# A change to a kernel

A Trainium2 kernel in raw Bass. Each change is traced through the code before it is run; then its result is given, and at the end why.

## The inputs

From the reference program:

~~~python
D_MODEL = 1024
BATCH = 1
SEQ = 512
DEPTH = 1
CHUNK = 64
CONV_CH = 512
CONV_WIDTH = 31
N_HEADS = 8
HEAD_DIM = 64
N_KV = 2
ATTN_W = N_HEADS * HEAD_DIM
IDX_HEADS = 8
IDX_DIM = 32
TOPK_MAX = 256
Q_BLOCK = 128
REL_BUCKETS = 32
REL_MAX_DIST = 128
N_GROUPS = 4
EXPERTS_PER_GROUP = 8
N_EXPERTS = N_GROUPS * EXPERTS_PER_GROUP
EXPERT_FF = 256
TOP_IN_GROUP = 2
EPS = 1e-6
SPLITS = (2 * CONV_CH, ATTN_W, N_KV * HEAD_DIM, N_KV * HEAD_DIM,
          IDX_HEADS * IDX_DIM, IDX_DIM, IDX_HEADS, D_MODEL, D_MODEL)
IN_COLS = 2 * CONV_CH + ATTN_W + 2 * N_KV * HEAD_DIM + IDX_HEADS * IDX_DIM + IDX_DIM + IDX_HEADS + 2 * D_MODEL
kernel_name = "hybrid_conv_dsa_hmoe_block"
_drawn_inputs = setup_inputs
def setup_inputs(seed: int = 0) -> dict:
    key = jax.random.key(seed)
    ks = jax.random.split(key, 24)
    nrm = lambda k, shape, scale: jax.random.normal(k, shape, jnp.float32) * scale
    D = D_MODEL
    return {
        "x": nrm(ks[0], (BATCH, SEQ, D), 1.0),
        "g_mix": 1.0 + nrm(ks[1], (DEPTH, D), 0.01),
        "w_in": nrm(ks[2], (DEPTH, D, IN_COLS), D ** -0.5),
        "conv_w": nrm(ks[3], (DEPTH, CONV_WIDTH, CONV_CH), CONV_WIDTH ** -0.5),
        "conv_b": nrm(ks[4], (DEPTH, CONV_CH), 0.01),
        "conv_ln_g": 1.0 + nrm(ks[5], (DEPTH, CONV_CH), 0.01),
        "conv_ln_b": nrm(ks[6], (DEPTH, CONV_CH), 0.01),
        "w_conv_out": nrm(ks[7], (DEPTH, CONV_CH, D), CONV_CH ** -0.5),
        "w_attn_out": nrm(ks[8], (DEPTH, ATTN_W, D), ATTN_W ** -0.5),
        "w_out": nrm(ks[9], (DEPTH, D, D), D ** -0.5),
        "rel_bias": nrm(ks[10], (REL_BUCKETS, N_HEADS), 0.5),
        "g_ffn": 1.0 + nrm(ks[11], (DEPTH, D), 0.01),
        "w_group_router": nrm(ks[12], (DEPTH, D, N_GROUPS), D ** -0.5),
        "b_group_router": nrm(ks[13], (DEPTH, N_GROUPS), 0.01),
        "w_expert_router": nrm(ks[14], (DEPTH, N_GROUPS, D, EXPERTS_PER_GROUP), D ** -0.5),
        "b_expert_router": nrm(ks[15], (DEPTH, N_GROUPS, EXPERTS_PER_GROUP), 0.01),
        "w_e_gate": nrm(ks[16], (DEPTH, N_EXPERTS, D, EXPERT_FF), D ** -0.5),
        "w_e_up": nrm(ks[17], (DEPTH, N_EXPERTS, D, EXPERT_FF), D ** -0.5),
        "w_e_down": nrm(ks[18], (DEPTH, N_EXPERTS, EXPERT_FF, D), EXPERT_FF ** -0.5),
        "g_final": 1.0 + nrm(ks[19], (D,), 0.01),
    }
def setup_inputs(seed=0):
    import zlib
    import numpy as np
    out = dict(_drawn_inputs(seed))
    spreads = {}
    factors = {'conv_ln_g': 16.42,
     'conv_ln_b': 15.753,
     'b_group_router': 23.119,
     'b_expert_router': 15.564,
     'g_final': 32.144,
     'g_mix': 3.13,
     'conv_b': 2.685,
     'g_ffn': 5.189}
    for name, (base, spread) in spreads.items():
        noise = np.random.default_rng([zlib.crc32(name.encode()), seed]).standard_normal(out[name].shape)
        drawn = base * np.exp(spread * noise) if base else spread * noise
        out[name] = __import__('jax').numpy.asarray(drawn.astype(out[name].dtype))
    for name, factor in factors.items():
        out[name] = (out[name] * factor).astype(out[name].dtype)
    return out
~~~

## The kernel

This version passes the check below. Parts that the changes do not touch are left out, as marked.

~~~python
from contextlib import ExitStack
import numpy as np
import concourse.bass as bass
from concourse import mybir
F32 = mybir.dt.float32
BF16 = mybir.dt.bfloat16
F32R = mybir.dt.float32r
I32 = mybir.dt.int32
U32 = mybir.dt.uint32
ALU = mybir.AluOpType
ACT = mybir.ActivationFunctionType
AX = mybir.AxisListType.X
P = 128
BANK = 512
# ... lines 15 to 31 left out
def descending(ap):
    (part, (step, n)) = ap.ap
    return bass.AP(ap.tensor, ap.offset + step * (n - 1), [part, [-step, n]])
# ... lines 35 to 38 left out
def build(nc, x, g_mix, w_in, conv_w, conv_b, conv_ln_g, conv_ln_b, w_conv_out, w_attn_out, w_out,
          rel_bias, g_ffn, w_gr, b_gr, w_er, b_er, w_e_gate, w_e_up, w_e_down, g_final, out):
    _, T, D = x.shape
    TB = T // P
# ... lines 43 to 50 left out
    NE = NG * EG
    FF = w_e_gate.shape[3]
    SLOTS = 32
    PAIRS = NE // 2
    RING = 4
    SETS = 3
    MAXT = 48
    LATE = 4
    assert PAIRS + (2 * T - PAIRS) // SLOTS < MAXT
# ... lines 60 to 70 left out
    with ExitStack() as ctx:
        def sb(name, shape, dt=F32):
            return ctx.enter_context(nc.sbuf_tensor(name, shape, dt))
        def sem(name):
            return ctx.enter_context(nc.semaphore(name))
        bank = [ctx.enter_context(nc.psum_tensor(f"bank{i}", [P, BANK], F32)) for i in range(8)]
# ... lines 77 to 130 left out
        xTs = kTf[:, 0:BANK].rearrange("p (k n) -> p k n", k=KD // 2)
# ... lines 132 to 140 left out
        before = sb("before", [P, P], BF16)
        iota = sb("iota", [P, 2 * MAXT])
# ... lines 143 to 167 left out
        gluf = glu[:, :, :].rearrange("p c n -> p (c n)")
        cut = [0]
        def piece(words):
            cut[0] += words
            return gluf[:, cut[0] - words:cut[0]]
        lg = piece(TB * LW).rearrange("p (b n) -> p b n", b=TB)
        gw = piece(12 * TB * EG).rearrange("p (u b n) -> p u b n", u=12, b=TB)
        gs = piece(16 * TB).rearrange("p (u b) -> p u b", u=16)
        e4 = piece(TB * NE).rearrange("p (b g e) -> p b g e", b=TB, g=NG)
        Mf = piece(2 * TB * NE).rearrange("p (c b e) -> p c b e", c=2, b=TB)
        Mb = mask[:, 768:832].bitcast(BF16).rearrange("p (b e) -> p b e", b=TB)
        Mpre = mask[:, 832:896].bitcast(BF16).rearrange("p (b e) -> p b e", b=TB)
        Mtot = mask[:, 896:912].bitcast(BF16)
        big = piece(4 * TB * NE).rearrange("p (u c b e) -> p u c b e", u=2, c=2, b=TB)
        rk = sb("rk", [P, 6, PAIRS])
        key_add, place_of, pair_id = rk[:, 0, :], rk[:, 1, :], rk[:, 2, :]
        order = sb("order", [P, PAIRS], I32)
        cnt = sb("cnt", [P, NE])
        cnti = sb("cnti", [P, NE], I32)
        nseg = sb("nseg", [P, PAIRS])
        tend = sb("tend", [P, PAIRS])
        hib = sb("hib", [P, NE])
        tab = sb("tab", [P, PAIRS + 2], I32)
        posc = sb("posc", [P, 2 * TB])
        hic = sb("hic", [P, 2 * TB])
        posi = sb("posi", [P, 2 * TB], I32)
        loi = sb("loi", [P, 2 * TB], I32)
        segi = sb("segi", [P, 2 * TB], I32)
        hi = sb("hi", [P, 2 * TB])
        ohhi = gluf[:, cut[0] - 768:cut[0]].rearrange("p (c n) -> p c n", c=2 * TB)
        sq = [gluf[:, o:o + PAIRS * PAIRS].rearrange("p (a b) -> p a b", a=PAIRS)
              for o in (cut[0] - 512, cut[0] - 256, cut[0])]
        ohlo = mask[:, 0:128].bitcast(BF16).rearrange("p (c n) -> p c n", c=2 * TB)
        ohv = ys[:, 2:4, :].rearrange("p k n -> p (k n)")[:, 0:768].bitcast(BF16).rearrange("p (c u n) -> p c u n", c=2 * TB, u=2)
        place = [gluf[:, o:o + BANK] for o in (2 * BANK, 3 * BANK)]
        no_rows = gluf[:, 0:BANK]
        diag = mask[:, 0:P]
        col_code = mask[:, P:2 * P]
        col_hit = gluf[:, BANK:2 * BANK].rearrange("p (b n) -> p b n", b=TB)
        col_w = [r.rearrange("p (b n) -> p b n", b=TB) for r in (mask[:, 2 * P:6 * P], gluf[:, 3 * BANK:4 * BANK])]
# ... lines 208 to 219 stand in the diff
        wts = sb("wts", [P, 2, TB])
        ld_x = [sem(f"ld_x{b}") for b in range(TB)]
        ld_rows = sem("ld_rows")
        ld_gmix = sem("ld_gmix")
        ld_relb = sem("ld_relb")
        ld_win = [sem("ld_win0"), sem("ld_win1")]
        ld_small = sem("ld_small")
        ld_wco = sem("ld_wco")
        ld_wao = sem("ld_wao")
        ld_wout = [sem("ld_wout0"), sem("ld_wout1")]
        ld_router = sem("ld_router")
        ld_gbc = sem("ld_gbc")
        st_bias = sem("st_bias")
        ld_bias = sem("ld_bias")
        st_h2 = sem("st_h2")
        ld_gu = [sem(f"ld_gu{i}") for i in range(SETS)]
        ld_dn = [sem(f"ld_dn{i}") for i in range(SETS)]
        gathered = [sem(f"gathered{u}") for u in range(RING)]
        scattered = [sem(f"scattered{u}") for u in range(RING)]
        ld_y = [[sem(f"ld_y{b}{c}") for c in range(2)] for b in range(TB)]
        st_out = sem("st_out")
        zeroed = sem("zeroed")
        names = """consts_ready ss_done var_ready rstd_ready h_ready cv_mm cv_ev xt_mm hhi_ready hlo_ready
            g_ready w_hi w_lo unit_mm unit_ev index_lo glu_done conv_step vt_mm vt_ev ix_mm ix_relu ix_acc
            mask_ready conv_ready ln_mm yc_ready sq_ready lnvar_ready lnstd_ready diag_ready z_ready silu_ready s_hi s_lo
            qk_mm lg_done nm_ready ex_done ri_ready p_ready pt_mm pt_ev pv_mm ot_ev o_hi o_lo gate_ready branch_ev
            merged m_hi m_lo wo_mm wo_ev h2_ready x2_mm x2_ev wr_ready
            rt_mm exp_in exp_out m_ready rank_mm oh_ready tab_mm tab_ready gu_half gu_mm silu_g hid_ready
            hidT_mm hidT_ev y_mm yev_a xg_mm xtev_a xtev_v idx_copy y_add hits_ready first_mm diagw_ready late_half col_ready late_ready place_mm place_ev late_mm late_add o_ready dve_chain pool_chain
            ys_free rows_ready xg_ready sidx_copy conv_pool order_ready""".split()
        S = {n: sem(n) for n in names}
        block = ctx.enter_context(nc.Block())
        pair_col = [c * P for c in (14, 12, 8, 10, 0, 2, 4, 6)] + [GATE0 + D + 2 * P * i for i in range(4)] \
            + [GATE0 + 2 * P * i for i in range(4)]
        assert QI0 == 14 * P
        NPROJ = 1 + 2 * len(pair_col)
        AO0, CO0, WO0 = NPROJ, NPROJ + KD, NPROJ + 2 * KD
        WO1 = WO0 + KD // 2
        NUNIT = WO0 + KD
        FREE0 = 20
# ... lines 260 to 280 left out
        assert sorted(place_rank) == list(range(PAIRS))
# ... lines 282 to 292 left out
        late_banks = (3, 4, 5, 6, 7, 0, 1, 2)
        def y_row(b, c):
            return yrow[:, 2 * ((b + 2) % TB) + c, :]
        w_in2 = w_in[0].rearrange("(p k) n -> p k n", k=KD)
        @block.sync
        def _(sp):
# ... lines 299 to 301 left out
            for p in range(len(pair_col)):
# ... lines 303 to 324 left out
                if p == 5:
                    sp.wait_ge(st_bias, 16)
                    sp.wait_ge(S["xt_mm"], 2 * TB)
                    sp.dma_start(bias, bass.AP(bias_dram.tensor, 0, [[1, P], [640, H], [1, T]]))\
# ... lines 329 to 334 left out
            for hf, before_ in ((0, CO0), (1, WO0)):
                sp.wait_ge(S["w_lo"], before_)
                sp.dma_start(wout[hf], wo_in[:, :, hf * BANK:(hf + 1) * BANK]).then_inc(ld_wout[hf], 16)
            sp.wait_ge(S["o_lo"], CC)
            sp.dma_start(g_ffn_bc, g_ffn.to_broadcast([P, D])).then_inc(ld_gbc, 16)
            def load_expert(slot, pair, e, half):
                rows = slice(half * (D // 2), (half + 1) * (D // 2))
                for m, w in enumerate((w_e_gate, w_e_up)):
                    sp.dma_start(w_gu[slot][:, e, m, half, :, :],
                                 w[0, bass.ds(pair * 2 + e, 1), rows, :].rearrange("a (p k) f -> p (a k) f", k=KD // 2))\
# ... lines 345 to 348 left out
            def load_down(slot, pair):
                for e in range(2):
                    sp.dma_start(w_dn[slot][:, e, :, :],
                                 w_e_down[0, bass.ds(pair * 2 + e, 1)].rearrange("a (j p) n -> p (a j) n", j=2))\
# ... lines 353 to 379 left out
            early = sp.value_load(tab[0:1, PAIRS + 1:PAIRS + 2], min_val=PAIRS - LATE, max_val=MAXT - 1 - LATE)
            def load_rows():
                sp.wait_ge(S["y_mm"], sp.value_load(tab[0:1, PAIRS - 2:PAIRS - 1], min_val=1, max_val=MAXT))
                for n in range(RING):
                    sp.wait_ge(scattered[n], ((early + (RING - 1 - n)) // RING) * 16)
                sp.wait_ge(zeroed, 16 * LATE)
                for b in range(TB):
                    for c in range(2):
                        sp.dma_start(y_row(b, c), y_dram[c * T + b * P:c * T + (b + 1) * P, :])\
                            .then_inc(ld_y[b][c], 16)
            for n in range(SETS, PAIRS):
                slot = n % SETS
                pair = sp.value_load(order[0:1, n:n + 1], min_val=0, max_val=PAIRS - 1)
                used = sp.value_load(tab[0:1, n - SETS + 1:n - SETS + 2], min_val=1, max_val=MAXT)
# ... lines 394 to 397 left out
                if n == PAIRS - 1:
# ... lines 399 to 405 left out
            for n in range(RING):
                sp.wait_ge(scattered[n], ((early + LATE + (RING - 1 - n)) // RING) * 16)
            for n in range(2):
                sp.wait_ge(S["o_ready"], TB + n)
                sp.dma_start(out[0, (TB - 1) * P:T, n * BANK:(n + 1) * BANK],
                             xr[:, TB - 1, n * BANK:(n + 1) * BANK]).then_inc(st_out, 16)
            sp.wait_ge(st_out, 16 * (TB + 1))
        @block.gpsimd
        def _(pool):
            g = nc.gpsimd
            done = [0]
            def link(ins):
                done[0] += 1
                ins.then_inc(S["pool_chain"], 1)
                pool.wait_ge(S["pool_chain"], done[0])
            for name in ("hid_ready", "hidT_mm", "hidT_ev", "yev_a") + ("ys_free",) * RING:
# ... lines 422 to 439 left out
            g.iota(iota[:], pattern=[[1, 2 * MAXT]], base=0, channel_multiplier=0, allow_small_or_imprecise_dtypes=True)
            g.iota(part1[:], pattern=[[1, 1]], base=1, channel_multiplier=1, allow_small_or_imprecise_dtypes=True)
            g.iota(blkcode[:], pattern=[[T, 2], [P, TB]], base=0, channel_multiplier=0,
                   allow_small_or_imprecise_dtypes=True)
            g.iota(half_tiles[:], pattern=[[0, PAIRS], [MAXT, 2]], base=0, channel_multiplier=0,
# ... lines 445 to 448 left out
            g.iota(rev[:], pattern=[[-1, EG]], base=EG, channel_multiplier=0, allow_small_or_imprecise_dtypes=True)
# ... lines 450 to 452 left out
            def split_lo(u):
                pool.wait_ge(S["w_hi"], u + 1)
                g.tensor_tensor(unit_part(u, 1), unit_raw(u), unit_part(u, 0).bitcast(F32), ALU.subtract)\
# ... lines 456 to 480 left out
            g.iota(pair_id, pattern=[[1, PAIRS // NG], [PAIRS // NG, NG]], base=0, channel_multiplier=0,
                   allow_small_or_imprecise_dtypes=True)
            link(g.iota(key_add, pattern=[[-1, PAIRS]], base=PAIRS - 1, channel_multiplier=0,
# ... lines 484 to 502 left out
            tiles = pool.value_load(tab[0:1, PAIRS:PAIRS + 1], min_val=PAIRS, max_val=MAXT - 1)
            pool.wait_ge(S["tab_ready"], 2)
            def gather(t, u):
                g.tensor_copy(gi1[:, u:u + 1], gidx[:, bass.ds(t, 1)] if not isinstance(t, int) else gidx[:, t:t + 1])\
# ... lines 507 to 509 left out
                g.indirect_dma_start(out=ring[:, u, :], out_offset=None, in_=h2_halves,
                                     in_offset=bass.IndirectOffsetOnAxis(ap=gi1[:, u:u + 1], axis=0),
# ... lines 512 to 520 left out
            for u in range(LATE):
                g.indirect_dma_start(out=y_halves,
                                     out_offset=bass.IndirectOffsetOnAxis(ap=late_si[:, u:u + 1], axis=0),
                                     in_=no_rows, in_offset=None,
                                     bounds_check=last_row, oob_is_err=False).then_inc(zeroed, 16)
            with pool.Fori(0, MAXT // RING) as i:
                for q in range(RING):
                    t = RING * i + q
                    with pool.If(t < tiles):
# ... lines 530 to 543 left out
                        g.tensor_copy(si1[:, q:q + 1], sidx[:, bass.ds(t, 1)]).then_inc(S["sidx_copy"], 1)
                        pool.wait_ge(S["sidx_copy"], t + 1)
                        pool.wait_ge(S["yev_a"], t + 2)
                        hold(5)
                        g.indirect_dma_start(out=y_halves,
                                             out_offset=bass.IndirectOffsetOnAxis(ap=si1[:, q:q + 1], axis=0),
# ... lines 550 to 556 left out
        def _(pe):
            mm = nc.tensor.matmul
# ... lines 559 to 578 left out
            def products(out_, a_parts, b_parts, start, stop):
                turns = ((0, 0), (0, 1), (1, 0))
                for x_, (p, q) in enumerate(turns):
                    last = mm(out_, a_parts[p], b_parts[q], start=start and x_ == 0, stop=stop and x_ == 2)
# ... lines 583 to 632 left out
            def logits(i, heads):
# ... lines 634 to 637 left out
                elif b:
                    pe.wait_ge(S["mask_ready"], b)
                for r in heads:
# ... lines 641 to 644 left out
                    mm(bank[2 + r % 3][:, 0:n], ident_b[:], mask_b[:, MOFF[b]:MOFF[b] + n], start=True, stop=False)
                for r in heads:
                    h = 4 * gr + r
                    lo = HEAD_DIM * (h % 2)
                    mm(bank[2 + r % 3][:, 0:n], qT[lo:lo + HEAD_DIM, h // 2, b * P:(b + 1) * P],
# ... lines 650 to 666 left out
            def heads_out(i):
# ... lines 668 to 671 left out
                for s in range(b + 1):
                    for par in range(2):
                        lo = HEAD_DIM * par
                        last = mm(bank[7][lo:lo + HEAD_DIM, 0:2 * P],
# ... lines 676 to 696 left out
            def channel_mean():
                pe.wait_ge(S["conv_ready"], 1)
                pe.wait_ge(S["conv_pool"], POOL_TAPS)
                for c in range(CC):
                    last = mm(bank[6][:], ones[:], yv[:, c, :], start=(c == 0), stop=(c == CC - 1))
                last.then_inc(S["ln_mm"], 1)
            def channel_variance():
                pe.wait_ge(S["sq_ready"], CC)
                for b in range(TB):
                    for c in range(CC):
                        last = mm(bank[7][:, b:b + 1], sT[:, c, b * P:(b + 1) * P], ones[:, 0:1],
                                  start=(c == 0), stop=(c == CC - 1))
                last.then_inc(S["ln_mm"], 1)
            def spread_rstd():
                pe.wait_ge(S["diag_ready"], 1)
                mm(bank[7][:], ones[:], score, start=True, stop=True).then_inc(S["ln_mm"], 1)
# ... lines 713 to 767 left out
            def router_logits(b, hf):
                turn = x2_turns.index((b, hf))
                pe.wait_ge(S["x2_ev"], turn + 1)
                for k in range(4 * hf, 4 * hf + 4):
                    last = mm(bank[1][:, b * LW:(b + 1) * LW], x2_T(turn)[:, (k - 4 * hf) * P:(k - 4 * hf + 1) * P], wr[:, k, :],
# ... lines 773 to 794 left out
                        transpose_x2(TB - 1, 1)
                    router_logits(b, hf)
            def keep_warm(n):
                for _ in range(n):
                    mm(bank[5][:], ones_b[:], mask_b[:, 0:BANK], start=True, stop=True)
            keep_warm(22)
            pe.wait_ge(S["m_ready"], 1)
            pe.wait_ge(S["wo_ev"], 2 * TB)
            flat = lambda a: a[:, :, :].rearrange("p b e -> p (b e)")
            mm(bank[2][:, 0:TB * NE], before[:], flat(Mb), start=True, stop=False)
            mm(bank[2][:, 0:TB * NE], ones_b[:], flat(Mpre), start=False, stop=True)
            mm(bank[3][:, 0:NE], ones_b[:], Mtot, start=True, stop=True).then_inc(S["rank_mm"], 1)
            pe.wait_ge(S["hits_ready"], 1)
            pe.wait_ge(S["h2_ready"], TB)
            for b in range(TB):
                for c in range(4):
                    e, half = divmod(c, 2)
                    last = mm(bank[5][32 * c:32 * c + 32, :], first_hit[:, b, e, :],
                              h2row[:, b, half * BANK:(half + 1) * BANK], start=(b == 0), stop=(b == TB - 1))
            last.then_inc(S["first_mm"], 1)
            def transpose_tile(t):
                pe.wait_ge(S["xg_ready"], t + 1)
                view = xg.rearrange("p (q k) -> p k q", k=KD // 2)
                for k in range(KD // 2):
                    last = tr(bank[6 + k // 2][:, k % 2 * P:(k % 2 + 1) * P], view[:, k, :], ident[:])
                    if k % 2:
                        last.then_inc(S["xg_mm"], 1)
            pe.wait_ge(S["x2_ev"], 2 * TB)
            transpose_tile(0)
            keep_warm(26)
            def table_products():
                pe.wait_ge(S["oh_ready"], 1)
                for cc in range(2 * TB):
                    for c in range(4):
                        last = mm(bank[4][32 * c:32 * c + 32, 0:2 * MAXT], ohlo[:, cc, :],
                                  ohv[:, cc, :, c // 2 * MAXT:(c // 2 + 1) * MAXT], start=(cc == 0),
                                  stop=(cc == 2 * TB - 1))
                last.then_inc(S["tab_mm"], 1)
            def late_rows(stack, k):
                b, n = late_turns[k]
                last = mm(bank[late_banks[k]][:], place[stack][:, b * P:(b + 1) * P], late[stack][:, n, :],
# ... lines 836 to 841 stand in the diff
                end = pe.value_load(tab[0:1, n + 1:n + 2] if isinstance(n, int) else tab[0:1, bass.ds(n + 1, 1)],
                                    min_val=1, max_val=MAXT - 1)
                if isinstance(n, int) and n == 0:
                    table_products()
# ... lines 846 to 852 stand in the diff
                    pe.wait_ge(S["xtev_a"], t + 1)
                    pe.wait_ge(S["xtev_v"], t + 1)
                    pe.wait_ge(S["hid_ready"], t + 1)
                    for half in range(2):
                        for k in range(KD // 2):
                            for c in range(4):
                                e, j = divmod(c, 2)
                                at_ = 64 * e + 32 * half
                                last = mm(bank[0][32 * c:32 * c + 32, 0:FF], xTs[:, k, at_:at_ + 32],
                                          w_gu[slot][:, e, :, half, k, j * P:(j + 1) * P],
                                          start=(half == 0 and k == 0), stop=(half == 1 and k == KD // 2 - 1))
                        if half == 0:
                            last.then_inc(S["gu_half"], 1)
                    last.then_inc(S["gu_mm"], 1)
                    transpose_tile(t + 1)
                    pe.wait_ge(S["hid_ready"], t + 2)
                    pe.wait_ge(S["hidT_ev"], t + 1)
                    tr(bank[1][:, 0:P], hid, ident[:]).then_inc(S["hidT_mm"], 1)
                    if last_pair:
                        pe.wait_ge(S["xtev_a"], t + 2)
                        pe.wait_ge(S["xtev_v"], t + 2)
                        for k in range(3, 6):
                            late_rows(0, k)
                    pe.wait_ge(S["hidT_ev"], t + 2)
                    pe.wait_ge(S["yev_a"], t + 1)
                    if last_pair:
                        late_rows(0, 6)
                    pe.wait_ge(ld_dn[slot], 32 * turn + 32)
                    for j in range(2):
                        for c in range(4):
                            e, n = divmod(c, 2)
                            at_ = 64 * e + 32 * j
                            last = mm(bank[2][32 * c:32 * c + 32, :], hidT[:, at_:at_ + 32],
# ... lines 886 to 891 stand in the diff
            with pe.Fori(1, PAIRS // SETS - 1) as i:
                for slot in range(SETS):
                    pair_tiles(SETS * i + slot, slot, i)
            pe.wait_ge(S["col_ready"], 2)
            for stack in range(2):
# ... lines 897 to 920 stand in the diff
            act.dma_start(gmix, g_mix.to_broadcast([P, D])).then_inc(ld_gmix, 16)
            def split_hi(u):
                if u == 0:
                    act.wait_ge(ld_small, 16)
                elif u < AO0:
                    p = (u - 1) // 2
                    act.wait_ge(ld_win[p % 2], 16 * (p // 2) + 16)
                elif u < CO0:
                    act.wait_ge(ld_wao, 16)
                elif u < WO0:
                    act.wait_ge(ld_wco, 16)
                else:
                    act.wait_ge(ld_wout[(u - WO0) // 4], 16)
                if u >= WO1:
                    act.wait_ge(S["unit_mm"], CO0 if u < WO1 + 2 else WO0)
                elif u >= 2:
                    act.wait_ge(S["unit_mm"], u - 1)
                a(unit_part(u, 0), unit_raw(u), ACT.Copy).then_inc(S["w_hi"], 1)
            def unit_out(u):
                act.wait_ge(S["unit_mm"], u + 1)
                src = bank[u % 2]
                if u == 0:
                    for i in range(4):
                        a(ki_part[32 * i:32 * i + 32, 0, :], src[0:ID, :], ACT.Copy)
                    last = a(wiT, src[ID:ID + IH, :], ACT.Copy)
                elif u < 3:
                    last = a(qi_part[:, 0, u - 1, :], src[:], ACT.Copy)
                elif u == 3:
                    for gr in range(2):
                        for lo in range(2):
                            last = a(kT[64 * lo:64 * lo + 64, gr, :], src[64 * gr:64 * gr + 64, :], ACT.Copy)
                elif u == 4:
                    last = a(vT, src[:], ACT.Copy)
                elif u < 9:
                    last = a(qT[:, u - 5, :], src[:], ACT.Copy, scale=HEAD_DIM ** -0.5)
                elif u < 13:
                    last = a(glu[:, u - 9, PAD:PAD + T], src[:], ACT.Copy)
                elif u < 17:
                    last = a(sig[:, u - 13, :], src[:], ACT.Sigmoid)
                elif u < 25:
                    last = a(gB[:, u - 17, :], src[:], ACT.Copy)
# ... lines 962 to 1136 left out
            x2_out(3)
            x2_square(1)
            x2_out(4)
            x2_out(5)
            x2_square(2)
            x2_out(6)
            x2_square(3)
            act.wait_ge(S["exp_in"], 1)
            a(gw[:, 1, :, 0:NG], gw[:, 0, :, 0:NG], ACT.Exp).then_inc(S["exp_out"], 1)
            act.wait_ge(S["exp_in"], 2)
            a(gs[:, 8, :], gs[:, 7, :], ACT.Exp).then_inc(S["exp_out"], 1)
            def rows_T(t):
                act.wait_ge(S["xg_mm"], 2 * t + 1)
                a(xTs[:, 0:2, :].rearrange("p k n -> p (k n)"), bank[6][:, 0:2 * P], ACT.Copy).then_inc(S["xtev_a"], 1)
            act.wait_ge(S["first_mm"], 1)
            a(xg, bank[5][:], ACT.Copy).then_inc(S["xg_ready"], 1)
            rows_T(0)
            act.wait_ge(S["xg_mm"], 2)
            a(xTs[:, 2:4, :].rearrange("p k n -> p (k n)"), bank[7][:, 0:2 * P], ACT.Copy).then_inc(S["xtev_v"], 1)
            act.wait_ge(S["tab_ready"], 1)
            early = act.value_load(tab[0:1, PAIRS + 1:PAIRS + 2], min_val=PAIRS - LATE, max_val=MAXT - 1 - LATE)
            def hidden_gate(t):
                act.wait_ge(S["gu_mm"], t + 1)
                act.wait_ge(S["hid_ready"], t + 1)
                a(sil, bank[0][:, 0:P], ACT.Silu).then_inc(S["silu_g"], 1)
                rows_T(t + 1)
                act.wait_ge(S["y_mm"], t + 1)
            with act.Fori(0, early) as t:
                hidden_gate(t)
                act.wait_ge(S["ys_free"], t + 1)
                a(ys[:, t % RING, :], bank[2][:], ACT.Copy).then_inc(S["yev_a"], 1)
            act.wait_ge(S["col_ready"], 1)
            a(diag, ident[:], ACT.Copy, scale=wts[:, 1, TB - 1:TB]).then_inc(S["diagw_ready"], 1)
            act.wait_ge(zeroed, 16 * LATE)
            for u in range(LATE):
                if u < 2:
                    act.wait_ge(S["place_mm"], u + 1)
                    a(place[u], bank[5 - u][:], ACT.Copy).then_inc(S["place_ev"], 1)
                hidden_gate(early + u)
                for n in range(2):
                    for e in range(2):
# ... lines 1178 to 1184 stand in the diff
            for b in range(TB - 1):
                act.wait_ge(S["late_add"], 2 * b + 2)
                a(junk[:, b * D:(b + 1) * D], xr[:, b, :], ACT.Square, accum_out=ss[:, 2, b:b + 1]).then_inc(S["ss_done"], 1)
            for n in range(2):
                act.wait_ge(S["late_add"], 2 * TB - 1 + n)
                a(junk[:, (TB - 1) * D + n * BANK:(TB - 1) * D + (n + 1) * BANK], xr[:, TB - 1, n * BANK:(n + 1) * BANK],
                  ACT.Square, accum_out=ss[:, 2, TB - 1:TB] if n else m8[:, 0:1]).then_inc(S["ss_done"], 1)
        @block.vector
        def _(dve):
            v = nc.vector
            done = [0]
            def link(ins):
                done[0] += 1
                ins.then_inc(S["dve_chain"], 1)
                dve.wait_ge(S["dve_chain"], done[0])
            def mean_square(which, b):
                dve.wait_ge(S["ss_done"], TB * which + b + 1)
                v.tensor_scalar(ss[:, which, b:b + 1], ss[:, which, b:b + 1], 1.0 / D, EPS, ALU.mult, ALU.add)\
                    .then_inc(S["var_ready"], 1)
            dve.wait_ge(ld_gmix, 16)
            def h_low(n):
                dve.wait_ge(S["hhi_ready"], n + 1)
                b, kh = n // 2, n % 2
                at_ = (slice(None), slice(4 * kh, 4 * kh + 4), slice(b * P, (b + 1) * P))
                v.tensor_tensor(h_lo[at_], bank[4 + n % 4][:].rearrange("p (k n) -> p k n", k=4),
                                h_hi[at_].bitcast(F32), ALU.subtract).then_inc(S["hlo_ready"], 1)
            mean_square(0, 0)
            for b in range(TB):
                if b + 1 < TB:
                    mean_square(0, b + 1)
                dve.wait_ge(S["rstd_ready"], b + 1)
                v.scalar_tensor_tensor(hrow[:, b, :], xr[:, b, :], rs[:, 0, b:b + 1], gmix, ALU.mult, ALU.mult)\
                    .then_inc(S["h_ready"], 1)
                if b >= 2:
                    h_low(2 * b - 4)
                    h_low(2 * b - 3)
            for n in range(2 * TB - 4, 2 * TB):
                h_low(n)
            dve.wait_ge(ld_relb, 16)
            dve.wait_ge(S["consts_ready"], 1)
            for lo, hi_, k in bucket_runs(-(P - 1), T - 1):
# ... lines 1226 to 1228 left out
            for i in range(4):
                last = v.tensor_tensor(ki_part[32 * i:32 * i + 32, 1, :], bank[0][0:ID, :],
                                       ki_part[0:ID, 0, :].bitcast(F32), ALU.subtract)
            last.then_inc(S["index_lo"], 1)
            for j in range(2):
                dve.wait_ge(S["unit_ev"], 2 + j)
                v.tensor_tensor(qi_part[:, 1, j, :], bank[1 - j][:], qi_part[:, 0, j, :].bitcast(F32), ALU.subtract)\
# ... lines 1236 to 1317 left out
            def attn_low(gr):
                for c in range(2 * gr, 2 * gr + 2):
                    dve.wait_ge(S["o_hi"], c + 1)
                    v.tensor_tensor(o_part[:, 1, c, :], oT[:, c, :], o_part[:, 0, c, :].bitcast(F32), ALU.subtract)\
# ... lines 1322 to 1364 left out
            for c in range(CC):
                dve.wait_ge(S["s_hi"], c + 1)
                v.tensor_tensor(s_part[:, 1, c, :], sT[:, c, :], s_part[:, 0, c, :].bitcast(F32), ALU.subtract)\
# ... lines 1368 to 1370 left out
            def merged_low(n):
                dve.wait_ge(S["m_hi"], n + 1)
                v.tensor_tensor(m_lo[:, n, :], gA[:, n, :], m_hi[:, n, :].bitcast(F32), ALU.subtract)\
# ... lines 1374 to 1391 left out
            def residual(hf, b):
                v.tensor_tensor(xr[:, b, hf * BANK:(hf + 1) * BANK], xr[:, b, hf * BANK:(hf + 1) * BANK],
# ... lines 1394 to 1414 left out
            def first_max(val, d, mxo, eqw, one, n):
                link(v.tensor_reduce(mxo, val, AX, ALU.max))
                link(v.tensor_tensor(d, val, spread(mxo, 2, n), ALU.subtract))
# ... lines 1418 to 1429 left out
            v.tensor_tensor(gs[:, 7, :], gs[:, 3, :], gs[:, 2, :], ALU.subtract).then_inc(S["exp_in"], 1)
# ... lines 1431 to 1444 left out
            v.tensor_tensor(first_hit.rearrange("p b e n -> p (b e) n"), spread(iota[:, 1:SLOTS + 1], 1, 2 * TB),
# ... lines 1446 to 1452 left out
            v.memset(tab[:, 0:1], 0)
            dve.wait_ge(S["consts_ready"], 3)
            key, rank, at_place = rk[:, 3, :], rk[:, 4, :], rk[:, 5, :]
            link(v.scalar_tensor_tensor(key, nseg[:], float(PAIRS), key_add, ALU.mult, ALU.add))
            link(v.tensor_tensor(sq[0], spread(key, 1, PAIRS), spread(key, 2, PAIRS), ALU.is_gt))
            link(v.tensor_reduce(rank, sq[0], AX, ALU.add))
            link(v.tensor_tensor(sq[1], spread(rank, 1, PAIRS), spread(place_of, 2, PAIRS), ALU.is_equal))
            v.tensor_tensor(sq[0], sq[1], spread(nseg[:], 1, PAIRS), ALU.mult)
            link(v.tensor_tensor(sq[2], sq[1], spread(pair_id, 1, PAIRS), ALU.mult))
            link(v.tensor_reduce(at_place, sq[0], AX, ALU.add))
            link(v.tensor_reduce(key, sq[2], AX, ALU.add))
            link(v.tensor_tensor_scan(tend[:], ones[:, 0:PAIRS], at_place, 0.0, ALU.mult, ALU.add))
            v.tensor_scalar(tab[:, PAIRS + 1:PAIRS + 2], tend[:, PAIRS - 1:PAIRS], -float(LATE), None, ALU.add)
            v.tensor_copy(tab[:, 1:PAIRS + 1], tend[:]).then_inc(S["tab_ready"], 1)
            v.tensor_copy(order[:], key).then_inc(S["order_ready"], 1)
            link(v.tensor_tensor(at_place, tend[:], at_place, ALU.subtract))
            link(v.tensor_tensor(sq[0], sq[1].rearrange("p a b -> p b a"),
                                 spread(at_place, 1, PAIRS), ALU.mult))
# ... lines 1471 to 1476 left out
            for c in range(2):
                v.tensor_tensor(big[:, 0, c, :, :], Mf[:, c, :, :], ranks, ALU.mult)
                last = v.tensor_tensor(big[:, 1, c, :, :], Mf[:, c, :, :], spread(hib[:], 1, TB), ALU.mult)
            link(last)
            v.tensor_reduce(hic[:], big[:, 1, :, :, :].rearrange("p c b e -> p (c b) e"), AX, ALU.add)
            link(v.tensor_reduce(posc[:], big[:, 0, :, :, :].rearrange("p c b e -> p (c b) e"), AX, ALU.add))
            link(v.tensor_copy(posi[:], posc[:]))
            v.tensor_scalar(loi[:], posi[:], SLOTS - 1, None, ALU.bitwise_and)
            link(v.tensor_scalar(segi[:], posi[:], 5, None, ALU.arith_shift_right))
            v.tensor_tensor(hi[:], segi[:], hic[:], ALU.add)
            link(v.tensor_copy(posc[:], loi[:]))
            v.tensor_tensor(ohlo, spread(iota[:, 0:SLOTS], 1, 2 * TB), spread(posc[:], 2, SLOTS), ALU.is_equal)
            link(v.tensor_tensor(ohhi, spread(iota[:], 1, 2 * TB), spread(hi[:], 2, 2 * MAXT), ALU.is_equal))
            v.tensor_scalar(ohv[:, :, 0, :], ohhi, part1[:], None, ALU.mult)
            v.tensor_tensor(ohv[:, :, 1, :], ohhi, spread(blkcode[:], 2, 2 * MAXT), ALU.mult).then_inc(S["oh_ready"], 1)
            v.memset(gidx[:, MAXT:MAXT + RING + 1], BIG_ROW)
            dve.wait_ge(S["tab_mm"], 1)
            v.tensor_copy(dst[:], bank[4][:, MAXT:2 * MAXT])
            link(v.tensor_scalar(inv[:], bank[4][:, 0:MAXT], 0.0, float(BIG_ROW), ALU.is_equal, ALU.mult))
            link(v.scalar_tensor_tensor(dst[:], bank[4][:, 0:MAXT], -1.0, dst[:],
                                        ALU.add, ALU.add))
            v.tensor_scalar(inv[:], inv[:], part_half[:], None, ALU.add)
            link(v.tensor_scalar(dsti[:], dst[:], 0.0, None, ALU.max))
            link(v.tensor_scalar(toki[:], dsti[:], T - 1, None, ALU.bitwise_and))
            v.scalar_tensor_tensor(sidx[:], dsti[:], 2.0, inv[:], ALU.mult, ALU.add)
            v.scalar_tensor_tensor(gidx[:, 0:MAXT], toki[:], 2.0, inv[:], ALU.mult, ALU.add)\
                .then_inc(S["tab_ready"], 1)
            dve.wait_ge(S["exp_out"], 2)
            link(v.tensor_reduce(gs[:, 4, :], gw[:, 1, :, 0:NG], AX, ALU.add))
            link(v.tensor_scalar(gs[:, 5, :], gs[:, 8, :], 1.0, None, ALU.add))
            link(v.tensor_tensor(gs[:, 6, :], gs[:, 4, :], gs[:, 5, :], ALU.mult))
            link(v.reciprocal(wts[:, 0, :], gs[:, 6, :]))
            link(v.tensor_tensor(wts[:, 1, :], wts[:, 0, :], gs[:, 8, :], ALU.mult))
            early = dve.value_load(tab[0:1, PAIRS + 1:PAIRS + 2], min_val=PAIRS - LATE, max_val=MAXT - 1 - LATE)
            v.tensor_copy(late_si[:], sidx[:, bass.ds(early, LATE)])
            for u in range(2):
                for e in range(2):
                    v.tensor_scalar(col_code[:, 64 * u + 32 * e:64 * u + 32 * e + 32], iota[:, 0:SLOTS],
                                    float(SLOTS * (MAXT * e + u)), None, ALU.add)
            link(v.tensor_scalar(hic[:], hi[:], tend[:, PAIRS - 1:PAIRS], float(LATE), ALU.subtract, ALU.add))
# ... lines 1517 to 1522 stand in the diff
                if stack:
                    link(v.tensor_scalar(hic[:], hic[:], -2.0 * SLOTS, None, ALU.add))
                for c in range(2):
                    link(v.tensor_tensor(col_hit, spread(col_code, 1, TB), spread(hic[:, c * TB:(c + 1) * TB], 2, P),
                                         ALU.is_equal))
                    link(v.tensor_tensor(col_hit if c else w, col_hit, spread(wts[:, c, :], 2, P), ALU.mult))
                v.tensor_tensor(w, w, col_hit, ALU.add).then_inc(S["col_ready"], 1)
            def rows_T(t):
                dve.wait_ge(S["xg_mm"], 2 * t + 2)
                v.tensor_copy(xTs[:, 2:4, :].rearrange("p k n -> p (k n)"), bank[7][:, 0:2 * P])\
                    .then_inc(S["xtev_v"], 1)
            dve.wait_ge(S["tab_ready"], 2)
            def next_rows(t):
                dve.wait_ge(S["rows_ready"], t + 1)
                v.tensor_copy(xg, ring[:, (t + 1) % RING, :]).then_inc(S["xg_ready"], 1)
            def hidden(t):
                dve.wait_ge(S["silu_g"], t + 1)
                dve.wait_ge(S["hidT_mm"], t + 1)
                v.tensor_tensor(hid, sil, bank[0][:, P:2 * P], ALU.mult).then_inc(S["hid_ready"], 1)
                rows_T(t + 1)
                dve.wait_ge(S["hidT_mm"], t + 2)
                v.tensor_copy(hidT, bank[1][:, 0:P]).then_inc(S["hidT_ev"], 1)
            for t in range(6):
                next_rows(t)
                hidden(t)
                if t in (3, 5):
                    late_columns((t - 3) // 2)
            with dve.Fori(6, early + LATE - 1) as t:
                next_rows(t)
                hidden(t)
            def add_row(b, c):
                dve.wait_ge(ld_y[b][c], 16)
                v.scalar_tensor_tensor(xr[:, b, :], y_row(b, c), wts[:, c, b:b + 1],
                                       xr[:, b, :], ALU.mult, ALU.add).then_inc(S["y_add"], 1)
# ... lines 1557 to 1563 stand in the diff
                dve.wait_ge(S["rstd_ready"], 2 * TB + b + 1)
# ... lines 1565 to 1570 stand in the diff
                add_row(b, c)
            hidden(early + LATE - 1)
            for b, c in rows_in[3:]:
                add_row(b, c)
            for k in range(4):
                add_late(k)
            mean_square(2, 0)
            add_late(4)
            dve.wait_ge(ld_gbc, 32)
            scale_out(0, whole)
            add_late(5)
            mean_square(2, 1)
            add_late(6)
            add_late(7)
            scale_out(1, whole)
            mean_square(2, 2)
            scale_out(2, whole)
            dve.wait_ge(S["ss_done"], 3 * TB)
            link(v.tensor_scalar(m8[:, 0:1], m8[:, 0:1], 1.0 / D, EPS, ALU.mult, ALU.add))
            dve.wait_ge(S["ss_done"], 3 * TB + 1)
            v.tensor_scalar(ss[:, 2, TB - 1:TB], ss[:, 2, TB - 1:TB], 1.0 / D, m8[:, 0:1], ALU.mult, ALU.add)\
                .then_inc(S["var_ready"], 1)
            for cols in halves:
                scale_out(3, cols)
_INS = ["x", "g_mix", "w_in", "conv_w", "conv_b", "conv_ln_g", "conv_ln_b", "w_conv_out", "w_attn_out", "w_out",
        "rel_bias", "g_ffn", "w_group_router", "b_group_router", "w_expert_router", "b_expert_router",
        "w_e_gate", "w_e_up", "w_e_down", "g_final"]
def kernel(**inputs):
    import concourse.bacc as bacc
    from concourse.bass_utils import run_bass_kernel_spmd
    nc = bacc.Bacc("TRN2", target_bir_lowering=False, num_devices=1)
    arrays, args = {}, []
    for name in _INS:
        a = np.ascontiguousarray(inputs[name])
        arrays[f"in_{name}"] = a
        args.append(nc.dram_tensor(f"in_{name}", a.shape, mybir.dt.from_np(a.dtype), kind="ExternalInput").ap())
    shape = tuple(inputs["x"].shape)
    args.append(nc.dram_tensor("out_0", shape, F32, kind="ExternalOutput").ap())
    build(nc, *args)
    r = run_bass_kernel_spmd(nc, [arrays], core_ids=[0])
    return r.results[0]["out_0"]
~~~

## The check

Each version is built for the chip and then run in the instruction-level simulator with its race detector on. The run must end, and the outputs must be finite and agree with the reference within bounds. A version can fail by a data race, a semaphore race, a deadlock, NaN or inf, wrong values, a read of memory that it has not written, or a refusal by the build. The simulator fills memory that was never written with NaN and refuses most reads of bytes that still belong to an earlier tile.

## Change 1, to the kernel above

~~~diff
--- before.py
+++ after.py
@@ -208,12 +208,15 @@
         first_hit = kTf[:, BANK:BANK + 2 * TB * SLOTS].rearrange("p (b e n) -> p b e n", b=TB, e=2)
         late = [r.rearrange("p (n f) -> p n f", n=2) for r in (gluf[:, 0:D], r1[:, 8192 + D:8192 + 2 * D])]
         late_si = sb("late_si", [P, LATE], U32)
+        tail_count = sb("tail_count", [P, 1], I32)
+        last_tiles = sb("last_tiles", [P, 1])
         inv = sb("inv", [P, MAXT])
         dst = sb("dst", [P, MAXT])
         dsti = sb("dsti", [P, MAXT], I32)
         toki = sb("toki", [P, MAXT], I32)
         sidx = sb("sidx", [P, MAXT], U32)
         gidx = sb("gidx", [P, MAXT + RING + 1], U32)
+        rows_upto, half_upto = dsti, toki
         carrier = sb("carrier", [P, 6])
         gi1 = sb("gi1", [P, RING], U32)
         si1 = sb("si1", [P, RING], U32)
@@ -836,6 +839,9 @@
                           start=(stack == 0), stop=(stack == 1))
                 if stack:
                     last.then_inc(S["late_mm"], 1)
+            def weighted_half(n):
+                mm(bank[late_banks[2 * TB - 2 + n]][:], diag, y_row(TB - 1, 1)[:, n * BANK:(n + 1) * BANK],
+                   start=False, stop=False)
             def pair_tiles(n, slot, turn, last_pair=False):
                 first = pe.value_load(tab[0:1, n:n + 1] if isinstance(n, int) else tab[0:1, bass.ds(n, 1)],
                                       min_val=0, max_val=MAXT - 1)
@@ -846,7 +852,7 @@
                 with pe.Fori(first, end) as t:
                     if last_pair:
                         pe.wait_ge(S["place_ev"], 2)
-                        pe.wait_ge(S["yev_a"], t)
+                        pe.wait_ge(S["yev_a"], pe.value_load(rows_upto[0:1, bass.ds(t, 1)], min_val=1, max_val=MAXT))
                         for k in range(3):
                             late_rows(0, k)
                     pe.wait_ge(ld_gu[slot], 128 * turn + 128)
@@ -886,6 +892,19 @@
                                       w_dn[slot][:, e, j, n * BANK:(n + 1) * BANK],
                                       start=(j == 0), stop=(j == 1))
                     last.then_inc(S["y_mm"], 1)
+                    if last_pair:
+                        pe.wait_ge(ld_y[TB - 1][1], 16)
+                        weighted_half(0)
+                        half_done = pe.value_load(half_upto[0:1, bass.ds(t, 1)], min_val=1, max_val=LATE)
+                        for k in range(2 * TB):
+                            if k == 0:
+                                pe.wait_ge(S["late_half"], half_done)
+                            elif k == 1:
+                                pe.wait_ge(S["yev_a"], t + 2)
+                            late_rows(1, k)
+                            if k == 3:
+                                late_rows(0, 2 * TB - 1)
+                                weighted_half(1)
             pe.wait_ge(S["tab_ready"], 1)
             for slot in range(SETS):
                 pair_tiles(slot, slot, 0)
@@ -897,24 +916,10 @@
                 for b in range(TB):
                     last = tr(bank[5 - stack][:, b * P:(b + 1) * P], col_w[stack][:, b, :], ident[:])
                 last.then_inc(S["place_mm"], 1)
+            early = pe.value_load(tab[0:1, PAIRS + 1:PAIRS + 2], min_val=PAIRS - LATE, max_val=MAXT - 1 - LATE)
+            pe.wait_ge(S["diagw_ready"], 1)
             for n in range((PAIRS // SETS - 1) * SETS, PAIRS):
                 pair_tiles(n, n % SETS, n // SETS, n == PAIRS - 1)
-            early = pe.value_load(tab[0:1, PAIRS + 1:PAIRS + 2], min_val=PAIRS - LATE, max_val=MAXT - 1 - LATE)
-            pe.wait_ge(S["diagw_ready"], 1)
-            pe.wait_ge(ld_y[TB - 1][1], 16)
-            def weighted_half(n):
-                mm(bank[late_banks[2 * TB - 2 + n]][:], diag, y_row(TB - 1, 1)[:, n * BANK:(n + 1) * BANK],
-                   start=False, stop=False)
-            weighted_half(0)
-            for k in range(2 * TB):
-                if k == 0:
-                    pe.wait_ge(S["late_half"], 1)
-                elif k == 1:
-                    pe.wait_ge(S["yev_a"], early + LATE + 1)
-                late_rows(1, k)
-                if k == 3:
-                    late_rows(0, 2 * TB - 1)
-                    weighted_half(1)
         @block.scalar
         def _(act):
             a = nc.scalar.activation
@@ -1178,7 +1183,7 @@
                         at_ = 64 * (u % 2) + 32 * e
                         last = a(late[u // 2][at_:at_ + 32, n, :], bank[2][32 * (2 * e + n):32 * (2 * e + n) + 32, :],
                                  ACT.Copy)
-                    if u == LATE - 1 and n == 0:
+                    if n == 0:
                         last.then_inc(S["late_half"], 1)
                 last.then_inc(S["yev_a"], 1)
             junk = conv_buf[:, :, :].rearrange("p k n -> p (k n)")
@@ -1517,6 +1522,10 @@
             link(v.scalar_tensor_tensor(hic[:], hic[:], float(SLOTS), posc[:], ALU.mult, ALU.add))
             link(v.tensor_scalar(dst[:], iota[:, 0:MAXT], tend[:, PAIRS - 1:PAIRS], -float(LATE), ALU.subtract, ALU.is_ge))
             v.scalar_tensor_tensor(sidx[:], dst[:], float(BIG_ROW), sidx[:], ALU.mult, ALU.add)
+            v.tensor_scalar(rows_upto[:], iota[:, 2:MAXT + 2], tend[:, PAIRS - 1:PAIRS], -1.0, ALU.min, ALU.add)
+            v.tensor_scalar(half_upto[:], iota[:, LATE + 1:MAXT + LATE + 1], tend[:, PAIRS - 1:PAIRS], 1.0, ALU.subtract, ALU.max)
+            link(v.tensor_tensor(last_tiles[:], tend[:, PAIRS - 1:PAIRS], tend[:, PAIRS - 2:PAIRS - 1], ALU.subtract))
+            v.tensor_scalar(tail_count[:], last_tiles[:], 2.0 * TB, -2.0 * TB, ALU.mult, ALU.add)
             v.memset(no_rows, 0.0).then_inc(S["late_ready"], 1)
             def late_columns(stack):
                 w = col_w[stack]
@@ -1557,7 +1566,7 @@
                 dve.wait_ge(S["y_add"], 2 * b + c + 1)
             def add_late(k):
                 b, n = late_turns[k]
-                dve.wait_ge(S["late_mm"], k + 1)
+                dve.wait_ge(S["late_mm"], (k + 1) + again)
                 v.tensor_tensor(xr[:, b, n * BANK:(n + 1) * BANK], xr[:, b, n * BANK:(n + 1) * BANK],
                                 bank[late_banks[k]][:], ALU.add).then_inc(S["late_add"], 1)
             def scale_out(b, cols):
@@ -1565,6 +1574,7 @@
                 v.scalar_tensor_tensor(xr[:, b, cols], xr[:, b, cols], rs[:, 2, b:b + 1], g_final_bc[:, cols],
                                        ALU.mult, ALU.mult).then_inc(S["o_ready"], 1)
             whole, halves = slice(0, D), (slice(0, BANK), slice(BANK, D))
+            again = dve.value_load(tail_count[0:1, 0:1], min_val=0, max_val=4 * TB)
             rows_in = [(b, c) for b in range(TB) for c in range(2)][:-1]
             next_rows(early + LATE - 1)
             for b, c in rows_in[0:3]:
~~~

### Trace

1. Hunks in order.
 - Hunk 1: adds `tail_count` [P,1] I32 and `last_tiles` [P,1]; aliases `rows_upto`/`half_upto` onto `dsti`/`toki`.
 - Hunk 2: moves `weighted_half` above `pair_tiles` (banks 1 and 2, `diag`, `y_row(3,1)`).
 - Hunk 3: the `yev_a` wait in the last pair takes its value from `rows_upto[t]`.
 - Hunk 4: places the stack-1 products, with waits on `ld_y[3][1]`, `late_half` and `yev_a`, inside the last pair's tile loop.
 - Hunk 5: puts `early` and the `diagw_ready` wait before pairs 12 to 15; deletes the old tail.
 - Hunk 6: ACT increments `late_half` for each of the four late tiles.
 - Hunk 7: DVE writes the two tables, `last_tiles` and `tail_count`.
 - Hunks 8 and 9: the `late_mm` wait in `add_late` gains `again`, loaded from `tail_count`.

2. Aliases. Are `dsti` and `toki` still needed? Their printed readers are the `toki`, `sidx` and `gidx` formulas. All are on DVE, before several `link` waits that come ahead of hunk 7. `late_si` and the later `sidx` update read `sidx`, not `dsti`. The Trainium skill describes VectorE's queue as strict FIFO, and completed links stand between the old reads and the new writes. Closed.

3. Operands. `iota` is [P,96]; the slices 2:50 and 5:53 fit and give 48 columns. The scalars are an fp32 [P,1] and an immediate, the form already used for `hic`. The results are small integers stored as I32. `link(... last_tiles ...)` precedes the read for `tail_count`. The new space is two one-word tensors.

4. Values. Let E = `early`, tiles = E+4 = `tend[15]`, and L = tiles in the last pair.
 - `rows_upto[t]` = min(t+2, E+4) − 1. At t=E+3 it is E+3, equal to the old `t`. At t=E+2 it is also E+3.
 - `yev_a` begins with one increment from gpsimd, so tile t done means t+2. E+3 therefore means tile E+1 is done, which completes `late[0]` (u=0,1). The old wait was one short when L=2; the new one covers it.
 - `half_upto[t]` = max(t+5−(E+4), 1): 4 at t=E+3, 3 at t=E+2. Both are within the declared 1 to 4.
 - ACT's `if n == 0:` now gives increments 1, 2, 3, 4 for u=0..3, so value 4 is exactly the first half of tile E+3. Closed.

5. Do the table reads follow the writes? On PE, `col_ready` ≥ 2 is waited before the last four pairs. DVE raises it in `late_columns`, after hunk 7 and after links that complete past it. On DVE, `tail_count` is loaded after the tile loop, far behind the links at t=3 and t=5. Both reads are ordered, and partition 0 is written. Closed.

6. The last pair with L=1, t=E+3.
 - `late_rows(0,0..2)` start banks 3, 4, 5; k=3..5 start banks 6, 7, 0 after `xtev_a`/`xtev_v` reach t+2; `late_rows(0,6)` starts bank 1 after `hidT_ev` reaches t+2.
 - The down products fill bank 2 and raise `y_mm`.
 - `weighted_half(0)` adds into bank 1 with `start=False`, over the group opened there. `late_half` ≥ 4 precedes `late_rows(1,0)`; `yev_a` ≥ t+2 = E+5 precedes k=1.
 - The old constant was `early + LATE + 1` = E+5, the same.
 - Only after that wait does `late_rows(0,7)` reopen bank 2 at k=3, so ACT's reads of bank 2 are over. `weighted_half(1)` follows, then k=7 closes the group. The sequence of matmuls is the old one.

7. `ld_y[3][1]` inside the loop. `load_rows` waits for `y_mm` ≥ `tab[14]` = `tend[13]`, scatters of early tiles, and `zeroed`. None needs the last pair's final matmul. Where SP calls it lies among left-out lines. Nothing printed makes a cycle here.

8. `late_mm`. Each pass raises it eight times (k=0..7), and `tail_count` = 8L−8. For L=1 `again` = 0 and the waits are 1..8 as before. For L=2 it is 8, waiting for the second pass. L=3 in the smallest pair would need 48 tiles, above the limit of 47, so `max_val=4 * TB` is wide enough.

9. The moved `pe.wait_ge(S["diagw_ready"], 1)` now stands before pair 12. What raises it? ACT does, after `with act.Fori(0, early) as t:`, so every early tile must already have passed PE.
 - PE has then finished only `tend[11]` tiles. The loop on ACT needs `gu_mm` and `y_mm` up to E = tiles−4.
 - If places 12 to 15 hold one tile each, E = `tend[11]`. Say tiles=30: PE finishes tile 25, ACT's last early trip is t=25, `transpose_tile(26)` was issued in that trip, and `rows_T(26)` can finish. ACT then needs `col_ready` 1, already raised by DVE. `diagw_ready` comes and PE goes on.
 - If place 12 holds two tiles, the last four hold at least five, E = `tend[11]`+1, and ACT waits for a `gu_mm` that PE will not issue until `diagw_ready`. That is a deadlock. For L=2 it would be certain, so the counts for several passes could not even be reached.

10. So the routing decides. `key` orders pairs descending by `nseg`, with each pair at least one tile. The condition is that at least four of sixteen pairs have both experts within 32 rows.
 - 1024 assignments over 32 experts average 32 each. A perfectly even random spread would give about a quarter to a third of pairs in one tile, near four or five pairs.
 - The inputs are not even. `conv_ln_g` is scaled by 16.42 ahead of a SiLU, which leaves a positive channel mean common to all tokens, and so a common part in the router logits. Group and expert loads then spread well beyond counting noise. A lightly chosen group has about half the rows per expert and gives several one-tile pairs by itself.
 - Four or more one-tile pairs is therefore likely, though not proved by the code.

11. Other orders under that condition. `diag` is written by ACT at the same point as before. PE waits for it once, before any `weighted_half`. The earlier wait only delays pairs 12 to 15. `place_mm` is issued before the wait, so ACT's u=0 and u=1 copies have their source, and `place_ev` reaches 2 before the last pair: u=1 needs only tile E, which is pair 12. Closed.

12. Weighing. The single serious hazard is the early `diagw_ready` wait, a deadlock if the four smallest pairs hold more than four tiles. With one tile each, the change keeps the old matmul order and counts. The riskiest new access is the stack-1 work in the loop over bank 2, closed by `pe.wait_ge(S["yev_a"], t + 2)`. The forecast is a pass, with the deadlock as the main alternative.

Verdict before the run: it passes the check (chance of passing: 76 in 100).

### Result

The version deadlocked.

~~~text
DeadlockException: Deadlock detected!
simulate(): machine quiescent with 6 timeline(s) still parked — deadlock:
  Core 0: ACT waits for PE, PE waits for ACT.
  The program has branches, so an instruction said to be still to come may never run.
  Core 0: ACT is stuck at I-4901 (EventSemaphore, just before kernel.py:1166): gu_mm (Sem210) is 23 and must be >= 24. PE I-3996 (Matmult, kernel.py:867) would add 1, but comes 42 instructions after I-3937, where PE is stuck; 3 more instructions would add to it.
  Core 0: PE is stuck at I-3937 (TensorLoad, kernel.py:846): diagw_ready (Sem224) is 0 and must be >= 1. ACT I-4923 (Activation, kernel.py:1174) would add 1, but comes 10 instructions after I-4901, where ACT is stuck.
  Core 0: DVE is stuck at I-6346 (EventSemaphore, just before kernel.py:1550): silu_g (Sem211) is 23 and must be >= 24. ACT I-4902 (Activation, kernel.py:1166) adds 1 on each pass of its loop, and ACT is stuck in that loop at I-4901; 4 more instructions would add to it.
  Core 0: PL is stuck at I-1409 (TensorTensor, kernel.py:501): yev_a (Sem216) is 24 and must be >= 25. ACT I-4919 (Activation, kernel.py:1172) adds 1 on each pass of its loop, and ACT is stuck in that loop at I-4901; 4 more instructions would add to it.
  Core 0: SP is stuck at I-6562 (FusedRegOps, just before kernel.py:346): gu_half (Sem209) is 23 and must be >= 26. PE I-3980 (Matmult, kernel.py:867) would add 1, but comes 26 instructions after I-3937, where PE is stuck; 3 more instructions would add to it.
~~~

## Trying a fix

Step 9 found it: PE, with `gu_mm` at 23, waits before pair 12 for `diagw_ready`, while ACT's early loop needs 24. The wait must stand after the last pair's down products, beside its only consumer, `weighted_half`, as in the old order.

~~~diff
--- before.py
+++ after.py
@@ -894,4 +894,5 @@
                     last.then_inc(S["y_mm"], 1)
                     if last_pair:
+                        pe.wait_ge(S["diagw_ready"], 1)
                         pe.wait_ge(ld_y[TB - 1][1], 16)
                         weighted_half(0)
@@ -918,5 +919,4 @@
                 last.then_inc(S["place_mm"], 1)
             early = pe.value_load(tab[0:1, PAIRS + 1:PAIRS + 2], min_val=PAIRS - LATE, max_val=MAXT - 1 - LATE)
-            pe.wait_ge(S["diagw_ready"], 1)
             for n in range((PAIRS // SETS - 1) * SETS, PAIRS):
                 pair_tiles(n, n % SETS, n // SETS, n == PAIRS - 1)
~~~

With at most three tiles in the last pair, every early tile has raised `y_mm` before the moved wait, so ACT can leave its loop and write `diag`. A later pass finds the count already at 1. The remaining risk is what the deadlock hid: the `ld_y` wait inside the loop against left-out SP lines, and the new table counts, which match the old ones for one tile. A pass is the likelier outcome. Chance of passing: 83 in 100.

The patched version passed the check.

The pass bears out the cause: with the wait moved, PE and ACT both finish. The patch cures the cycle and adds no unneeded order. It gives up nothing of the change but the early place of that wait. The try's "must stand after the last pair's down products" is too strict: with at most three tiles in the last pair, waiting once just before pair 15 would also do. That bound is what `max_val=4 * TB` declares for `tail_count`; the printed lines do not prove it. "match the old ones" is wrong for `late_half`: for one tile the count is 4, formerly 1, for the same event. Passes over several tiles are not separately proven, and the patched version was not run on a chip.

## Why change 1 failed

The deciding rule: an increment can never arrive if the signalling engine must first pass a wait for work that the waiter issues only after its own wait. Before the change the `diagw_ready` wait stood after every `pair_tiles` call, so PE had issued all that ACT's early loop waits for. A chip would hang too; the Trainium skill's hang-debugging page names unsatisfiable semaphore waits as a cause.

The trace in hindsight. Step 9 found the cycle and its condition. Step 10 held the hang unlikely: it took "`key` orders pairs descending by `nseg`" to mean that places 12 to 15 would be the four smallest pairs. That was assumed. The printed `sq[1]` compares `rank` with `place_of`, and `place_rank` is asserted only to be a permutation, so places need not descend.

The run refutes the assumed order: 23 tiles over twelve descending places would leave one in each of the last four, giving `early` 23, yet ACT was in trip 23, which needs `early` of at least 24.

Step 8's "smallest pair" and step 12's "four smallest pairs" rest on the same error, and the activation argument in step 10 proves no tile count. Step 11 inherits it where it takes tile E to be pair 12.

Before the run, `tail_count` already showed the intent to allow several tiles in the last pair. Step 9 had noted that two tiles there make the hang certain; that should have weighed against a pass. The patched version needs no such condition on places 12 to 14, because its wait follows the last pair's down products.

To carry over. When a wait is moved ahead of work, compare what its engine has issued by then with what the signalling engine needs before its increment. Where those counts depend on data, take them from the order that the code sets up, not from an assumed one.
